# A change to a kernel

A Trainium2 kernel in Tile. Each change is traced through the code before it is run; then its result is given, and at the end why.

## The inputs

From the reference program:

~~~python
D_MODEL = 1024
BATCH = 1
SEQ = 512
DEPTH = 1
HEAD_DIM = 64
RWKV_WIDTH = D_MODEL // 2
MOBA_WIDTH = D_MODEL - RWKV_WIDTH
RWKV_HEADS = RWKV_WIDTH // HEAD_DIM
MOBA_HEADS = MOBA_WIDTH // HEAD_DIM
DECAY_RANK = 32
AAA_RANK = 32
GATE_RANK = 96
GN_EPS = 64e-5
L2_EPS = 1e-12
MOBA_BLOCK = 256
MOBA_TOPK = 3
Q_CHUNK = 128
N_GROUPS = 4
EXPERTS_PER_GROUP = 8
D_EXPERT = 256
EXPERT_TOPK = 2
LN_EPS = 1e-5
DEEPNORM_ALPHA = float((2 * DEPTH) ** 0.25)
DEEPNORM_BETA = float((8 * DEPTH) ** -0.25)
NEG_INF = -1e30
RWKV_SPLITS = (RWKV_WIDTH, RWKV_WIDTH, RWKV_WIDTH, DECAY_RANK, AAA_RANK, GATE_RANK)
MOBA_SPLITS = (MOBA_WIDTH, MOBA_WIDTH, MOBA_WIDTH)
RWKV_COLS = sum(RWKV_SPLITS)
IN_COLS = RWKV_COLS + sum(MOBA_SPLITS)
kernel_name = "rwkv7_moba_hier_moe_deepnorm"
_drawn_inputs = setup_inputs
def setup_inputs(seed: int = 0) -> dict:
    key = jax.random.key(seed)
    ks = jax.random.split(key, 32)
    f32 = jnp.float32
    D = D_MODEL
    nrm = lambda k, shape, s: jax.random.normal(k, shape, f32) * s
    return {
        "x": nrm(ks[0], (BATCH, SEQ, D), 1.0),
        "w_in": nrm(ks[1], (D, IN_COLS), D ** -0.5),
        "mu_shift": jax.random.uniform(ks[2], (RWKV_COLS,), f32),
        "w0": nrm(ks[3], (RWKV_WIDTH,), 0.5),
        "w_lora_up": nrm(ks[4], (DECAY_RANK, RWKV_WIDTH), 0.1 * DECAY_RANK ** -0.5),
        "a0": nrm(ks[5], (RWKV_WIDTH,), 0.1),
        "a_lora_up": nrm(ks[6], (AAA_RANK, RWKV_WIDTH), 0.1 * AAA_RANK ** -0.5),
        "g_lora_up": nrm(ks[7], (GATE_RANK, RWKV_WIDTH), GATE_RANK ** -0.5),
        "k_k": 0.85 + nrm(ks[8], (RWKV_WIDTH,), 0.05),
        "k_a": 1.0 + nrm(ks[9], (RWKV_WIDTH,), 0.05),
        "r_k": nrm(ks[10], (RWKV_HEADS, HEAD_DIM), 0.1),
        "gn_w": 1.0 + nrm(ks[11], (RWKV_WIDTH,), 0.01),
        "gn_b": nrm(ks[12], (RWKV_WIDTH,), 0.01),
        "w_out": nrm(ks[13], (D, D), DEEPNORM_BETA * D ** -0.5),
        "ln1_g": 1.0 + nrm(ks[14], (D,), 0.01),
        "ln1_b": nrm(ks[15], (D,), 0.01),
        "w_group": nrm(ks[16], (D, N_GROUPS), D ** -0.5),
        "b_group": nrm(ks[17], (N_GROUPS,), 0.01),
        "w_expert": nrm(ks[18], (D, N_GROUPS * EXPERTS_PER_GROUP), D ** -0.5),
        "b_expert": nrm(ks[19], (N_GROUPS * EXPERTS_PER_GROUP,), 0.01),
        "w1_exp": nrm(ks[20], (N_GROUPS, EXPERTS_PER_GROUP, D, D_EXPERT), D ** -0.5),
        "w3_exp": nrm(ks[21], (N_GROUPS, EXPERTS_PER_GROUP, D, D_EXPERT), D ** -0.5),
        "w2_exp": nrm(ks[22], (N_GROUPS, EXPERTS_PER_GROUP, D_EXPERT, D), DEEPNORM_BETA * D_EXPERT ** -0.5),
        "ln2_g": 1.0 + nrm(ks[23], (D,), 0.01),
        "ln2_b": nrm(ks[24], (D,), 0.01),
    }
def setup_inputs(seed=0):
    import zlib
    import numpy as np
    out = dict(_drawn_inputs(seed))
    spreads = {}
    factors = {'w_lora_up': 8.0,
     'a0': 3.434,
     'a_lora_up': 4.569,
     'k_k': 8.0,
     'k_a': 3.345,
     'gn_w': 8.0,
     'gn_b': 8.0,
     'ln1_g': 3.723,
     'ln1_b': 3.895,
     'b_group': 8.0,
     'b_expert': 6.824,
     'ln2_g': 5.815,
     'ln2_b': 5.697}
    for name, (base, spread) in spreads.items():
        noise = np.random.default_rng([zlib.crc32(name.encode()), seed]).standard_normal(out[name].shape)
        drawn = base * np.exp(spread * noise) if base else spread * noise
        out[name] = __import__('jax').numpy.asarray(drawn.astype(out[name].dtype))
    for name, factor in factors.items():
        out[name] = (out[name] * factor).astype(out[name].dtype)
    return out
~~~

## The kernel

This version passes the check below.

~~~python
from contextlib import ExitStack
import numpy as np
import concourse.bass as bass
import concourse.tile as tile
from concourse import mybir
from concourse._compat import with_exitstack
F32 = mybir.dt.float32
F32R = mybir.dt.float32r
BF = mybir.dt.bfloat16
I32 = mybir.dt.int32
AF = mybir.ActivationFunctionType
OP = mybir.AluOpType
AX = mybir.AxisListType
ALPHA = float(2.0 ** 0.25)
NEGC = float(np.exp(-0.5))
NE = 32
CAP = 64
BASE = 7416
XW = 2784
EARLY = [
    ("tri", 130), ("bdone", 128), ("i64", 64), ("m16d", 64), ("minc", 64),
    ("mstr", 128), ("m16", 128), ("m32", 128), ("d16", 16), ("bm16", 8), ("hsel", 4),
    ("sel", 15 * 128),
]
LATE = [("ident", 128), ("iota512", 512)]
MID = [("cen", 128), ("qs", 4), ("nsig", 8), ("tie", 8), ("idc", 12), ("iota64", 64), ("tris", 128), ("lim", 7)]
def const_array(which):
    p = np.arange(128)
    h, s = p // 64, p % 64
    c = {}
    tri = np.zeros((128, 2, 65), np.float32)
    for k in range(65):
        for cc in range(2):
            tri[:, cc, k] = (h == cc) * ((s < k).astype(np.float32) - (s < 32).astype(np.float32))
    c["tri"] = tri.reshape(128, 130)
    c["ident"] = np.eye(128)
    same = (h[:, None] == h[None, :]).astype(np.float32)
    c["bdone"] = same
    c["cen"] = np.eye(128) - same / 64.0
    t = np.arange(64)
    c["i64"] = (s[:, None] == t[None, :])
    c["m16d"] = (s[:, None] // 16 == t[None, :] // 16) & (s[:, None] < t[None, :])
    c["minc"] = s[:, None] <= t[None, :]
    c["mstr"] = same * (s[:, None] < s[None, :])
    c["m16"] = same * ((s[:, None] // 32 == s[None, :] // 32) & (s[:, None] % 32 < 16) & (s[None, :] % 32 >= 16))
    c["m32"] = same * ((s[:, None] < 32) & (s[None, :] >= 32))
    c["d16"] = (p[:, None] % 16 == np.arange(16)[None, :])
    c["bm16"] = (p[:, None] // 16 == np.arange(8)[None, :])
    hs = (h[:, None] == np.arange(2)[None, :]).astype(np.float32)
    c["hsel"] = np.concatenate([hs, hs / 64.0], 1)
    sel = np.zeros((128, 15, 128), np.float32)
    for sp in range(15):
        sel[:, sp, :] = p[:, None] == (16 * (p // 16) + sp)[None, :]
    c["sel"] = sel.reshape(128, -1)
    c["iota64"] = np.broadcast_to(np.arange(1, 65), (128, 64))
    c["iota512"] = np.broadcast_to(np.arange(512), (128, 512))
    c["idc"] = np.stack([np.stack([0 * p + i, p, 0 * p + 1], 1) for i in range(4)], 1)
    c["tie"] = np.broadcast_to(8 - np.arange(8), (128, 8))
    c["lim"] = np.broadcast_to(64 * np.arange(1, 8), (128, 7))
    hh = 2.0 ** (2 - np.arange(8))
    c["qs"] = 1.0 / hh[2 * np.arange(4)[None, :] + h[:, None]]
    c["nsig"] = np.broadcast_to(-0.125 * hh, (128, 8))
    c["tris"] = (p[:, None] < p[None, :])
    return np.concatenate([np.asarray(c[n], np.float32).reshape(128, w) for n, w in which], 1)
def bias_array():
    p = np.arange(128)[:, None]
    u = np.arange(512)[None, :] - 384
    return np.where(u > p, np.float32(-8e30), (u - p).astype(np.float32)).astype(np.float32)
PC = {n: i for i, n in enumerate(
    ["muG"] + [f"mu{q}{hp}" for hp in range(4) for q in "KRV"] + ["muA"]
    + [f"{q}{hp}" for q in ("kk", "ka", "rk", "a0", "gw", "gb") for hp in range(4)])}
NPC = len(PC)
class Arena:
    def __init__(self, t, n, off=0):
        self.t = t
        self.free_list = [(off, n)]
        self.used = {}
    def alloc(self, n):
        n = (n + 7) // 8 * 8
        for i, (o, m) in enumerate(self.free_list):
            if m >= n:
                self.free_list[i] = (o + n, m - n)
                if m == n:
                    self.free_list.pop(i)
                self.used[o] = n
                return o
        return None
    def free(self, o):
        n = self.used.pop(o)
        self.free_list.append((o, n))
        self.free_list.sort()
        m = []
        for a, b in self.free_list:
            if m and m[-1][0] + m[-1][1] == a:
                m[-1] = (m[-1][0], m[-1][1] + b)
            else:
                m.append((a, b))
        self.free_list = m
class Buf:
    def __init__(self, n, arenas):
        for a in arenas:
            o = a.alloc(n)
            if o is not None:
                self.A, self.o, self.n = a, o, n
                return
        raise MemoryError(f"{n} words: free {[a.free_list for a in arenas]}")
    @property
    def f(self):
        return self.A.t[:, self.o:self.o + self.n]
    @property
    def g(self):
        return self.f.bitcast(F32)
    @property
    def i(self):
        return self.f.bitcast(I32)
    @property
    def b(self):
        return self.A.t.bitcast(BF)[:, 2 * self.o:2 * (self.o + self.n)]
    def free(self):
        self.A.free(self.o)
def v3(ap, a):
    return ap.rearrange("p (a b) -> p a b", a=a)
def v4(ap, a, b):
    return ap.rearrange("p (a b c) -> p a b c", a=a, b=b)
IOTA = sum(w for n, w in MID[:[n for n, _ in MID].index("iota64")])
LAB, CUR = {}, [""]
@with_exitstack
def layer(ctx: ExitStack, tc: tile.TileContext, xT, xt, wb, wad, pc, wla, al, gl, cst, cst2, cst3, abias, wout,
          lnp, wr, br, wex, out, dbg=None):
    nc = tc.nc
    PE, V, S, P, SP = nc.tensor, nc.vector, nc.scalar, nc.gpsimd, nc.sync
    pool = ctx.enter_context(tc.tile_pool(name="sb", bufs=1))
    pps = ctx.enter_context(tc.tile_pool(name="ps", bufs=1, space=bass.MemoryType.PSUM))
    pdr = ctx.enter_context(tc.tile_pool(name="dr", bufs=1, space=bass.MemoryType.DRAM))
    base = Arena(pool.tile([128, BASE], F32, name="base"), BASE)
    B = [pps.tile([128, 512], F32, name=f"bank{i}") for i in range(8)]
    hdram = pdr.tile([512, 1024], F32, name="hdram")
    rot, serial = {}, {}
    lab = CUR
    def area(tag, dt=F32):
        n = {"a": 4096, "b": 2048, "x": XW}[tag[0]]
        k = serial[tag] = serial.get(tag, 0) + 1
        return Arena(pool.tile([128, n], dt, name=f"{tag}_{k}", tag=tag, bufs=1), n)
    def bank(ids):
        k = rot.get(ids, 0)
        rot[ids] = k + 1
        return B[ids[k % len(ids)]]
    def T(n, *where):
        return Buf(n, where or (base,))
    def note(ins):
        LAB[ins.ins.name] = lab[0]
        return ins
    def mm(o, l, r, start=True, stop=True):
        return note(PE.matmul(o, l, r, start=start, stop=stop, skip_group_check=True))
    def tp(o, i):
        return note(PE.transpose(o, i, late("ident")))
    def bc(ap, n):
        return ap[:, None, :].to_broadcast([128, n, ap.shape[1]])
    def rsqrt(y, x, t):
        V.tensor_scalar(t.bitcast(I32), x.bitcast(I32), 1, None, op0=OP.logical_shift_right)
        V.tensor_scalar(y.bitcast(I32), t.bitcast(I32), -1.0, float(0x5F3759DF), op0=OP.mult, op1=OP.add)
        for _ in range(3):
            V.tensor_tensor(t, y, y, op=OP.mult)
            V.scalar_tensor_tensor(t, t, -0.5, x, op0=OP.mult, op1=OP.mult)
            V.scalar_tensor_tensor(y, t, 1.5, y, op0=OP.add, op1=OP.mult)
    CE, CL, CM = (sum(w for _, w in q) for q in (EARLY, LATE, MID))
    HB = T(4096)
    Cl = T(CL)
    IDX, GT, NX, SUM, SML = T(32), T(16), T(8), T(8), T(48)
    Gl, SG = T(512), T(512)
    PCt, OM, HA, Cm = T(NPC), T(14), T(8), T(CM)
    H0 = Arena(base.t, 2048, HB.o)
    yo = [HB.f[:, 2048 + 512 * j:2560 + 512 * j] for j in range(4)]
    hb = v3(HB.f, 4)
    idf, idi = IDX.f[:, 0:16], IDX.i[:, 16:32]
    A = {i: area(f"a{i}", F32R if i < 2 else F32) for i in range(7)}
    BB = {i: area(f"b{i}", F32R if i < 2 else F32) for i in range(7)}
    XA = area("x")
    xraw = T(4096, A[3])
    xh, xl = T(4096, A[0]), T(4096, A[1])
    xr3 = v3(xraw.f, 8)
    Wad = T(256)
    SP.dma_start(Wad.f, wad)
    for q in range(4):
        SP.dma_start(xraw.f[:, q * 1024:(q + 1) * 1024], xT[:, q * 1024:(q + 1) * 1024])
    SP.dma_start(PCt.f, pc)
    order = [0, 1, 2, 3, 4, 5, 6] + [13, 14, 15, 16, 17, 18] + [7, 8, 9] + list(range(19, 25)) + [10, 11, 12]
    wseq = [wb[k] for k in order] + [wout[k] for k in range(8)]
    raws = [T(1024, BB[2]) for _ in range(2)]
    wsets = [(T(1024, BB[r]), T(1024, BB[r])) for r in range(2)]
    nload = [0]
    def load_w():
        k = nload[0]
        if k < len(wseq):
            SP.dma_start(raws[k % 2].f, wseq[k])
            nload[0] += 1
    load_w()
    Ce = T(CE, XA)
    offs = {}
    for which, buf in ((EARLY, Ce), (LATE, Cl), (MID, Cm)):
        o = 0
        for n, w in which:
            offs[n] = (buf, o, w)
            o += w
    def cc(n):
        buf, o, w = offs[n]
        return buf.f[:, o:o + w]
    late = cc
    DW, AD, Wla, Al = (T(512, A[2]) for _ in range(4))
    SP.dma_start(Wla.f[0:33], wla)
    SP.dma_start(Al.f, al)
    load_w()
    SP.dma_start(Ce.f, cst)
    SP.dma_start(Cl.f, cst2)
    SP.dma_start(Cm.f, cst3)
    SP.dma_start(Gl.f[0:96], gl)
    V.tensor_scalar(OM.f, PCt.f[:, 0:14], -1.0, 1.0, op0=OP.mult, op1=OP.add)
    def pcol(n):
        return PCt.f[:, PC[n]:PC[n] + 1]
    def omc(n):
        return OM.f[:, PC[n]:PC[n] + 1]
    V.tensor_scalar(HA.f[:, 0:4], PCt.f[:, PC["a00"]:PC["a00"] + 4], 0.5, None, op0=OP.mult)
    V.tensor_scalar(HA.f[:, 4:8], PCt.f[:, PC["ka0"]:PC["ka0"] + 4], 0.5, None, op0=OP.mult)
    PB = (0, 1)
    LB = (2, 3)
    lab[0] = "ad"
    psad = bank(LB)
    for k in range(8):
        g = k // 2
        mm(psad[32 * g:32 * g + 32, :], Wad.f[:, 32 * k:32 * k + 32], xr3[:, k, :], start=(k % 2 == 0), stop=(k % 2 == 1))
    for q in range(8):
        s = slice(q * 512, (q + 1) * 512)
        S.activation(xh.f[:, s], xraw.f[:, s], AF.Copy)
        V.tensor_tensor(xl.f[:, s], xraw.f[:, s], xh.g[:, s], op=OP.subtract)
    def shift_evac(ps, o, col):
        S.activation(o, ps, AF.Copy, scale=omc(col))
        V.scalar_tensor_tensor(o[:, 1:], ps[:, 0:511], pcol(col), o[:, 1:], op0=OP.mult, op1=OP.add)
    shift_evac(psad, AD.f, "muA")
    Wad.free()
    xh3, xl3 = v3(xh.f, 8), v3(xl.f, 8)
    nsplit = [0]
    def split_w(sets=None):
        k = nsplit[0]
        nsplit[0] += 1
        hi, lo = (sets or wsets)[k % 2]
        raw = raws[k % 2]
        S.activation(hi.f, raw.f, AF.Copy)
        P.tensor_tensor(lo.f, raw.f, hi.g, op=OP.subtract)
        load_w()
        return hi, lo
    def proj(ps):
        hi, lo = split_w()
        h3, l3 = v3(hi.f, 8), v3(lo.f, 8)
        for k in range(8):
            mm(ps, h3[:, k, :], xh3[:, k, :], start=(k == 0), stop=False)
            mm(ps, h3[:, k, :], xl3[:, k, :], start=False, stop=False)
            mm(ps, l3[:, k, :], xh3[:, k, :], start=False, stop=(k == 7))
    lab[0] = "G0"
    psg = bank(PB)
    proj(psg)
    G0 = T(512, A[4])
    shift_evac(psg, G0.f, "muG")
    S.activation(DW.f[0:32], G0.f[96:128], AF.Tanh)
    P.memset(DW.f[32:33], 1.0)
    S.activation(SG.f[0:96], G0.f[0:96], AF.Tanh, scale=0.5)
    P.tensor_scalar(SG.f[0:96], SG.f[0:96], 0.5, 0.5, op0=OP.mult, op1=OP.add)
    G0.free()
    xraw.free()
    st = {}
    fac = T(32)
    smls = [T(8), T(8)]
    CH = [(T(128), T(128)) for _ in range(2)]
    AX_ = {0: A[4], 1: BB[4], 2: A[4], 3: BB[4]}
    QK = [(T(512, A[5]), T(512, A[5])) for _ in range(4)]
    vt = T(2048, BB[6])
    def feat(hp):
        lab[0] = f"feat{hp}"
        d = st[hp] = {}
        c8 = lambda t: v3(t, 8)
        k, kks, kkn, k2, sig = (T(512, A[3]) for _ in range(5))
        E, Ei = T(520, A[3]), T(520, A[3])
        th = T(512, A[2])
        AR, BKt = d["AR"], d["BK"] = T(1024, AX_[hp]), T(1024, AX_[hp])
        Vt, bv = d["V"], d["bv"] = T(512, A[4]), T(512, A[4])
        sig3 = v3(sig.f, 4)
        ar = c8(AR.f)
        E3, Ei3 = v3(E.f, 8), v3(Ei.f, 8)
        ps = bank(LB)
        for i in range(4):
            mm(ps[:, 128 * i:128 * i + 128], DW.f[0:33, 128 * i:128 * i + 128], Wla.f[0:33, 128 * hp:128 * hp + 128])
        S.activation(sig.f, ps, AF.Tanh, scale=0.5)
        P.tensor_scalar(sig.f, sig.f, 0.5, 0.5, op0=OP.mult, op1=OP.add)
        ps = bank(LB)
        mm(ps, Al.f[:, 128 * hp:128 * hp + 128], AD.f)
        S.activation(th.f, ps, AF.Tanh, bias=HA.f[:, hp:hp + 1], scale=0.5)
        ps = bank(PB)
        proj(ps)
        shift_evac(ps, k.f, f"muK{hp}")
        S.activation(kks.f, k.f, AF.Square, scale=pcol(f"kk{hp}"))
        pn = bank(LB)
        for i in range(4):
            mm(pn[:, 2 * i:2 * i + 2], kks.f[:, 128 * i:128 * i + 128], cc("hsel")[:, 0:2], start=(i == 0))
        nx = T(24)
        V.tensor_scalar(nx.f[:, 0:8], pn[:, 0:8], 1e-24, None, op0=OP.max)
        rsqrt(nx.f[:, 8:16], nx.f[:, 0:8], nx.f[:, 16:24])
        pi = bank(LB)
        for i in range(4):
            for h in range(2):
                mm(pi[64 * h:64 * h + 64, 128 * i:128 * i + 128],
                   nx.f[:, 8 + 2 * i + h:9 + 2 * i + h].to_broadcast([128, 64]), late("ident"), start=(i == 0))
        nx.free()
        V.scalar_tensor_tensor(kkn.f, k.f, pcol(f"kk{hp}"), pi, op0=OP.mult, op1=OP.mult)
        for q in range(2):
            pe = bank(LB)
            for i in range(2):
                mm(pe[:, 130 * i:130 * i + 130], sig3[:, 2 * q + i, :], cc("tri"))
            S.activation(E.f[:, 260 * q:260 * q + 260], pe[:, 0:260], AF.Exp, scale=-NEGC)
            S.activation(Ei.f[:, 260 * q:260 * q + 260], pe[:, 0:260], AF.Exp, scale=NEGC)
        V.scalar_tensor_tensor(ar[:, :, 0:64], c8(kkn.f), -1.0, E3[:, :, 0:64], op0=OP.mult, op1=OP.mult)
        V.scalar_tensor_tensor(kkn.f, th.f, 1.0, kkn.f, op0=OP.add, op1=OP.mult)
        P.tensor_scalar(k2.f, th.f, -1.0, HA.f[:, 4 + hp:5 + hp], op0=OP.add, op1=OP.mult)
        V.scalar_tensor_tensor(k2.f, k2.f, 1.0, k.f, op0=OP.add, op1=OP.mult)
        V.scalar_tensor_tensor(c8(BKt.f[:, 0:512]), c8(kkn.f), 0.5, Ei3[:, :, 1:65], op0=OP.mult, op1=OP.mult)
        P.tensor_tensor(c8(BKt.f[:, 512:1024]), c8(k2.f), Ei3[:, :, 1:65], op=OP.mult)
        V.tensor_tensor(fac.f[:, 8 * hp:8 * hp + 7], E3[:, 0:7, 64], Ei3[:, 1:8, 0], op=OP.mult)
        ps = bank(PB)
        proj(ps)
        r = kks
        shift_evac(ps, r.f, f"muR{hp}")
        P.tensor_tensor(ar[:, :, 64:128], c8(r.f), E3[:, :, 1:65], op=OP.mult)
        V.scalar_tensor_tensor(r.f, r.f, pcol(f"rk{hp}"), k2.f, op0=OP.mult, op1=OP.mult)
        ps = bank(PB)
        proj(ps)
        shift_evac(ps, Vt.f, f"muV{hp}")
        pn = bank(LB)
        mm(pn, cc("bdone"), r.f)
        V.tensor_tensor(bv.f, pn, Vt.f, op=OP.mult)
        P.tensor_scalar(bv.f, bv.f, pcol(f"gb{hp}"), None, op0=OP.add)
        for t in (k, kks, kkn, k2, E, Ei, sig, th):
            t.free()
    def attn_qk(m):
        lab[0] = f"qk{m}"
        ps = bank(PB)
        proj(ps)
        S.activation(QK[m][0].f, ps, AF.Copy, scale=cc("qs")[:, m:m + 1])
        ps = bank(PB)
        proj(ps)
        V.tensor_copy(QK[m][1].f, ps)
        ps = bank(PB)
        proj(ps)
        vf = T(512, A[2])
        S.activation(vf.f, ps, AF.Copy)
        pt = bank(LB)
        for j in range(4):
            tp(pt[:, 128 * j:128 * j + 128], vf.f[:, 128 * j:128 * j + 128])
        S.activation(v3(vt.f, 4)[:, :, 128 * m:128 * m + 128], v3(pt, 4), AF.Copy)
        vf.free()
    def attn(i):
        n = 128 * (i + 1)
        po = B[1]
        for m in range(4):
            lab[0] = f"att{i}"
            q, k = QK[m]
            sml = smls[m % 2].f
            mx, nm, sm, ri = (sml[:, 2 * j:2 * j + 2] for j in range(4))
            scs = SC[m % 2]
            for h in range(2):
                hs = slice(64 * h, 64 * h + 64)
                ps = B[2 + h]
                mm(ps[:, 0:n], q.f[hs, 128 * i:128 * i + 128], k.f[hs, 0:n])
                V.tensor_tensor_reduce(scs[h].f[:, 0:n], ps[:, 0:n], DT.f[:, 512 - n:512], 1.0, -3e38,
                                       op0=OP.add, op1=OP.max, accum_out=mx[:, h:h + 1])
            V.tensor_tensor(nm, mx, cc("nsig")[:, 2 * m:2 * m + 2], op=OP.mult)
            for h in range(2):
                S.activation(scs[h].f[:, 0:n], scs[h].f[:, 0:n], AF.Exp, bias=nm[:, h:h + 1],
                             scale=0.125 * 2.0 ** (2 - 2 * m - h), accum_out=sm[:, h:h + 1])
            V.reciprocal(ri, sm)
            for h in range(2):
                P.tensor_scalar(scs[h].f[:, 0:n], scs[h].f[:, 0:n], ri[:, h:h + 1], None, op0=OP.mult)
                pp = B[0]
                for j in range(i + 1):
                    tp(pp[:, 128 * j:128 * j + 128], scs[h].f[:, 128 * j:128 * j + 128])
                S.activation(PT[h].f[:, 0:n], pp[:, 0:n], AF.Copy)
            for j in range(i + 1):
                for h in range(2):
                    mm(po[64 * h:64 * h + 64, 128 * m:128 * m + 128],
                       v3(vt.f, 4)[:, j, 128 * m + 64 * h:128 * m + 64 * h + 64], PT[h].f[:, 128 * j:128 * j + 128],
                       start=(j == 0 and m == 0), stop=(j == i))
        y_h, y_l = YB[i % 2]
        S.activation(y_h.f, po, AF.Copy)
        V.tensor_tensor(y_l.f, po, y_h.g, op=OP.subtract)
    def pre(hp, W, RB):
        lab[0] = f"pre{hp}"
        d = st[hp]
        AR, Vt = v3(d["AR"].f, 8), v3(d["V"].f, 8)
        BD = [T(1024, *W) for _ in range(2)]
        bd = [v3(t.f, 8) for t in BD]
        for w in range(2):
            P.memset(bd[w][0:64, :, 64:128], 0.0)
            P.memset(bd[w][64:128, :, 0:64], 0.0)
            src = v3(d["BK"].f[:, 512 * w:512 * w + 512], 8)
            for h in range(2):
                q = slice(64 * h, 64 * h + 64)
                S.activation(bd[w][q, :, q], src[q], AF.Copy)
        T16, T32, RB_, KB_, VB, RH = (T(1024, *W) for _ in range(6))
        AkT = T(1024, *W)
        t16, t32, arb, ark, vb, rh, akt = (v3(t.f, 8) for t in (T16, T32, RB_, KB_, VB, RH, AkT))
        Tc, z, zt = T(128, *W), T(128, *W), T(128, *W)
        tc3, z3, zt3 = (v3(t.f, 8) for t in (Tc, z, zt))
        pr = T(256, *W)
        P.memset(vb[0:64, :, 64:128], 0.0)
        P.memset(vb[64:128, :, 0:64], 0.0)
        for g in range(2):
            cs = slice(4 * g, 4 * g + 4)
            pa, pk = bank(RB), bank(RB)
            pa4, pk4 = v3(pa, 4), v3(pk, 4)
            for c in range(4):
                mm(pa4[:, c, :], bd[0][:, 4 * g + c, :], AR[:, 4 * g + c, :])
            for c in range(4):
                mm(pk4[:, c, :], bd[1][:, 4 * g + c, :], AR[:, 4 * g + c, :])
            V.tensor_tensor(v3(pr.f, 4), pa4[:, :, 0:64], bc(cc("m16d"), 4), op=OP.mult)
            V.tensor_reduce(tc3[:, cs, :], pr.f.rearrange("p (c q t) -> p c t q", c=4, q=4), axis=AX.X, op=OP.add)
            for dst, src, m in ((t16, pa4, "m16"), (t32, pa4, "m32"), (akt, pk4, "mstr")):
                V.tensor_tensor(dst[:, cs, :].rearrange("p c (h t) -> p c h t", h=2),
                                src[:, :, None, 0:64].to_broadcast([128, 4, 2, 64]),
                                cc(m).rearrange("p (h t) -> p h t", h=2)[:, None].to_broadcast([128, 4, 2, 64]),
                                op=OP.mult)
            V.tensor_tensor(arb[:, cs, 0:64], pa4[:, :, 64:128], bc(cc("minc"), 4), op=OP.mult)
            V.tensor_tensor(ark[:, cs, 0:64], pk4[:, :, 64:128], bc(cc("minc"), 4), op=OP.mult)
        V.tensor_copy(z3, bc(cc("d16"), 8))
        sel = v3(cc("sel"), 15)
        for s in range(15):
            if s % 4 == 0:
                psl = bank(RB)
            o = v3(psl, 4)[:, s % 4, :]
            mm(o, sel[:, s, :], Tc.f)
            o3 = v3(o, 8)
            V.tensor_tensor(zt3[:, :, s + 1:], o3[:, :, s + 1:], z3[:, :, s:s + 1].to_broadcast([128, 8, 15 - s]), op=OP.mult)
            V.tensor_tensor(z3[:, :, s + 1:], z3[:, :, s + 1:], zt3[:, :, s + 1:], op=OP.add)
        for g in range(2):
            cs = slice(4 * g, 4 * g + 4)
            for src, dst in ((bd[0], arb), (bd[1], ark)):
                pt = bank(RB)
                for c in range(4):
                    tp(v3(pt, 4)[:, c, :], src[:, 4 * g + c, :])
                S.activation(dst[0:64, cs, 64:128], v3(pt, 4)[0:64, :, 0:64], AF.Copy)
                V.tensor_copy(dst[64:128, cs, 64:128], v3(pt, 4)[64:128, :, 64:128])
            for wh in range(2):
                pt = bank(RB)
                for c in range(4):
                    src = AR[:, 4 * g + c, 0:64] if wh == 0 else Vt[:, 4 * g + c, :]
                    tp(v3(pt, 4)[0:64, c, :], src)
                pt4 = v3(pt, 4)
                if wh == 0:
                    S.activation(rh[0:64, cs, 0:64], pt4[0:64, :, 0:64], AF.Copy)
                    V.tensor_copy(rh[64:128, cs, 0:64], pt4[0:64, :, 64:128])
                else:
                    S.activation(vb[0:64, cs, 0:64], pt4[0:64, :, 0:64], AF.Copy)
                    V.tensor_copy(vb[64:128, cs, 64:128], pt4[0:64, :, 64:128])
            pv = bank(RB)
            for c in range(4):
                mm(v3(pv, 4)[:, c, :], akt[:, 4 * g + c, :], vb[:, 4 * g + c, :])
            S.activation(rh[0:64, cs, 64:128], v3(pv, 4)[0:64, :, 0:64], AF.Copy)
            V.tensor_copy(rh[64:128, cs, 64:128], v3(pv, 4)[64:128, :, 64:128])
        for t in (AkT, pr, zt, Tc, *BD):
            t.free()
        qg, oh = AR, v3(d["BK"].f, 8)
        bufs, G = [], []
        for g in range(2):
            cs = slice(4 * g, 4 * g + 4)
            Z, X, Y, WB = T(512, *W), T(512, *W), T(512, *W), T(1024, *W)
            bufs += [Z, X, Y, WB]
            P.tensor_tensor(Z.f.rearrange("p (c q t) -> p c q t", c=4, q=8),
                            z3[:, cs, None, :].to_broadcast([128, 4, 8, 16]),
                            cc("bm16")[:, None, :, None].to_broadcast([128, 4, 8, 16]), op=OP.mult)
            wb5 = WB.f.rearrange("p (c w h j) -> p c w h j", c=4, w=2, h=2)
            P.memset(wb5[0:64, :, :, 1, :], 0.0)
            P.memset(wb5[64:128, :, :, 0, :], 0.0)
            G.append((g, cs, Z, X, Y, v3(Z.f, 4), v3(X.f, 4), v3(Y.f, 4), wb5, v4(WB.f, 4, 2)))
        def both(banks, work, evac):
            for g, cs, Z, X, Y, z4, x4, y4, wb5, w4 in G:
                ps = B[RB[banks[g]]]
                for c in range(4):
                    work(v3(ps, 4)[:, c, :], c, 4 * g + c, z4[:, c, :], x4[:, c, :], y4[:, c, :])
                evac(ps, g, Z, X, Y)
        def copy(g, o, i):
            if g == 0:
                S.activation(o, i, AF.Copy)
            else:
                V.tensor_copy(o, i)
        both((0, 1), lambda o, c, k, z, x, y: tp(o, z), lambda ps, g, Z, X, Y: copy(g, X.f, ps))
        both((2, 0), lambda o, c, k, z, x, y: mm(o, t16[:, k, :], x), lambda ps, g, Z, X, Y: copy(g, Y.f, ps))
        both((1, 2), lambda o, c, k, z, x, y: mm(o, y, z),
             lambda ps, g, Z, X, Y: V.tensor_tensor(Z.f, ps, Z.f, op=OP.add))
        both((0, 1), lambda o, c, k, z, x, y: mm(o, z, rh[:, k, :], start=(c == 0), stop=False),
             lambda ps, g, Z, X, Y: copy(g, X.f, ps))
        both((2, 2), lambda o, c, k, z, x, y: mm(o, t32[:, k, :], x), lambda ps, g, Z, X, Y: copy(g, Y.f, ps))
        both((0, 1), lambda o, c, k, z, x, y: mm(o, z, y, start=False), lambda *a: None)
        for g, cs, Z, X, Y, z4, x4, y4, wb5, w4 in G:
            p14 = B[RB[g]].rearrange("p (c w j) -> p c w j", c=4, w=2)
            S.activation(wb5[0:64, :, :, 0, :], p14[0:64], AF.Copy)
            V.tensor_copy(wb5[64:128, :, :, 1, :], p14[64:128])
        for g, cs, Z, X, Y, z4, x4, y4, wb5, w4 in G:
            pq, po = (B[RB[2]], B[RB[0]]) if g == 0 else (B[RB[1]], B[RB[2]])
            for c in range(4):
                mm(v3(pq, 4)[:, c, :], w4[:, c, 0, :], arb[:, 4 * g + c, :])
            for c in range(4):
                mm(v3(po, 4)[:, c, :], w4[:, c, 1, :], arb[:, 4 * g + c, :], stop=False)
                mm(v3(po, 4)[:, c, :], vb[:, 4 * g + c, :], ark[:, 4 * g + c, :], start=False)
            V.tensor_tensor(qg[:, cs, 64:128], v3(pq, 4)[:, :, 0:64], AR[:, cs, 64:128], op=OP.add)
            V.tensor_tensor(qg[:, cs, 0:64], v3(pq, 4)[:, :, 64:128], bc(cc("i64"), 4), op=OP.add)
            S.activation(oh[:, cs, :], v3(po, 4), AF.Copy)
        for t in bufs + [z, T16, T32, RB_, KB_, VB, RH]:
            t.free()
        d["V"].free()
    def chain(hp, cb):
        lab[0] = f"chain{hp}"
        d = st[hp]
        qg, oh = v3(d["AR"].f, 8), v3(d["BK"].f, 8)
        Y = yo[hp]
        ST, SB_ = CH[hp % 2]
        P.memset(SB_.f, 0.0)
        P.tensor_copy(Y[:, 0:64], oh[:, 0, 0:64])
        for h in range(2):
            q = slice(64 * h, 64 * h + 64)
            P.tensor_copy(SB_.f[q, q], oh[q, 0, 64:128])
        for c in range(1, 8):
            ps = bank(cb)
            tp(ps[:, 128:256], SB_.f)
            S.activation(ST.f, ps[:, 128:256], AF.Copy, scale=fac.f[:, 8 * hp + c - 1:8 * hp + c])
            mm(ps[:, 0:128], ST.f, qg[:, c, :])
            if c < 7:
                for h in range(2):
                    q = slice(64 * h, 64 * h + 64)
                    V.tensor_tensor(SB_.f[q, q], ps[q, 0:64], oh[q, c, 64:128], op=OP.add)
            V.tensor_tensor(Y[:, 64 * c:64 * c + 64], ps[:, 64:128], oh[:, c, 0:64], op=OP.add)
        for t in (d["AR"], d["BK"]):
            t.free()
    def gnorm(hp, GB):
        lab[0] = f"gn{hp}"
        d = st[hp]
        Y = yo[hp]
        yc, sq = T(512, A[4], BB[4]), T(512, A[4], BB[4])
        pcn = bank(GB)
        mm(pcn, cc("cen"), Y)
        S.activation(sq.f, pcn, AF.Square)
        S.activation(yc.f, pcn, AF.Copy)
        pv = bank(GB)
        for i in range(4):
            mm(pv[:, 2 * i:2 * i + 2], sq.f[:, 128 * i:128 * i + 128], cc("hsel")[:, 2:4], start=(i == 0))
        nx = T(24)
        V.tensor_scalar(nx.f[:, 0:8], pv[:, 0:8], 64e-5, None, op0=OP.add)
        rsqrt(nx.f[:, 8:16], nx.f[:, 0:8], nx.f[:, 16:24])
        pi = bank(GB)
        for i in range(4):
            for h in range(2):
                mm(pi[64 * h:64 * h + 64, 128 * i:128 * i + 128],
                   nx.f[:, 8 + 2 * i + h:9 + 2 * i + h].to_broadcast([128, 64]), late("ident"), start=(i == 0))
        nx.free()
        V.scalar_tensor_tensor(yc.f, yc.f, pcol(f"gw{hp}"), pi, op0=OP.mult, op1=OP.mult)
        P.tensor_tensor(yc.f, yc.f, d["bv"].f, op=OP.add)
        pg = bank(GB)
        mm(pg, Gl.f[0:96, 128 * hp:128 * hp + 128], SG.f[0:96])
        V.tensor_tensor(Y, yc.f, pg, op=OP.mult)
        for t in (yc, sq, d["bv"]):
            t.free()
    RB = (4, 5, 6)
    CB_, GB = (7,), LB
    W = (A[6], BB[3], BB[5], H0, A[2])
    feat(0)
    pre(0, W, RB)
    chain(0, CB_)
    for j in range(1, 4):
        if j > 1:
            attn_qk(2 * j - 4)
            attn_qk(2 * j - 3)
        feat(j)
        gnorm(j - 1, GB)
        pre(j, W, RB)
        chain(j, CB_)
    for t in (DW, AD, Wla, Al):
        t.free()
    SC = [[T(512, A[3]) for _ in range(2)] for _ in range(2)]
    PT = [T(512, A[3]) for _ in range(2)]
    DT = T(512, A[3])
    SP.dma_start(DT.f, abias)
    A[2] = area("a2", F32R)
    YB = [(T(512, A[2]), T(512, A[2])) for _ in range(2)]
    attn(3)
    attn(2)
    gnorm(3, (6, 7))
    LNP = T(2048, BB[3])
    for j in range(2):
        SP.dma_start(LNP.f[:, 1024 * j:1024 * j + 1024], lnp[j:j + 1, :].to_broadcast([128, 1024]))
    P.tensor_scalar(LNP.f[:, 0:1024], LNP.f[:, 0:1024], -0.125, None, op0=OP.mult)
    lab[0] = "split"
    for t in (xh, xl, *wsets[0], *wsets[1]):
        t.free()
    yh, yl = ([T(512, BB[0], BB[1]) for _ in range(4)] for _ in range(2))
    WO = [(T(1024, A[0], A[1]), T(1024, A[0], A[1])) for _ in range(4)]
    def split_o(f):
        w = WO[f]
        split_w([w, w])
    for f in range(4):
        split_o(f)
        S.activation(yh[f].f, yo[f], AF.Copy)
        V.tensor_tensor(yl[f].f, yo[f], yh[f].g, op=OP.subtract)
    for i in range(4):
        SP.dma_start(hb[:, i, :], xt[:, 1024 * i:1024 * i + 1024])
    def oproj(ps, fs, yy, ns):
        for f in fs:
            y_h, y_l = yy(f)
            first, last = f == fs[0], f == fs[-1]
            mm(ps, y_h, WO[f][0].f[:, ns], start=first, stop=False)
            mm(ps, y_h, WO[f][1].f[:, ns], start=False, stop=False)
            mm(ps, y_l, WO[f][0].f[:, ns], start=False, stop=last)
    lab[0] = "opa"
    for i in range(4):
        for n in range(2):
            ps = bank((4, 5))
            ns = slice(512 * n, 512 * n + 512)
            oproj(ps, range(4), lambda f: (yh[f].f[:, 128 * i:128 * i + 128], yl[f].f[:, 128 * i:128 * i + 128]), ns)
            V.scalar_tensor_tensor(hb[:, i, ns], hb[:, i, ns], ALPHA, ps, op0=OP.mult, op1=OP.add)
    A[6], A[4] = area("a6", F32R), area("a4", F32R)
    WO += [(T(1024, A[6], A[4]), T(1024, A[6], A[4])) for _ in range(4)]
    for f in range(4, 8):
        split_o(f)
    for t in (Ce, Gl, SG, fac, *CH[0], *CH[1]):
        t.free()
    GA = [T(1024)]
    P.memset(GA[0].f, 0.0)
    SA, SB = [0, 1, 3, 5, 2, 4, 6], [4, 0, 1, 3, 2, 5]
    wa_, wb_ = {}, {}
    def load_a(e, ids):
        wa_[e] = area(f"a{ids[e % len(ids)]}").t
        lab[0] = f"La{e}"
        SP.dma_start(wa_[e], wex[e, :, 0:4096])
    def load_b(e, ids, eng=SP):
        wb_[e] = area(f"b{ids[e % len(ids)]}").t
        lab[0] = f"Lb{e}"
        return eng.dma_start(wb_[e], wex[e, :, 4096:6144])
    for e in range(2):
        load_a(e, SA)
        load_b(e, SB)
    load_a(2, SA)
    WR, BR, CBt = T(288), T(36), T(128)
    SP.dma_start(WR.f, wr)
    SP.dma_start(BR.f, br[0:1, :].to_broadcast([128, 36]))
    onesb, trisb = CBt.b[:, 0:128], CBt.b[:, 128:256]
    P.memset(onesb, 1.0)
    P.tensor_copy(trisb, late("tris"))
    Mb = T(64)
    mb = v3(Mb.b, 4)
    SMs = [T(400, BB[5]), T(400, BB[5])]
    HTr, rrs = T(1024, BB[5]), [T(80, BB[5]) for _ in range(2)]
    BB[2] = area("b2")
    OHt, LT = [T(256, BB[2]) for _ in range(2)], T(1024, BB[2])
    so = [0, 0]
    def small(n):
        o = so[0]
        so[0] += n
        return SMs[so[1]].f[:, o:o + n]
    def lnorm(src, dst, g, b, sums=None, tmp=None):
        x, y, t = small(4), small(4), small(4)
        if sums is None:
            mv, stt = small(2), small(12)
            for n in range(2):
                V.bn_stats(stt[:, 6 * n:6 * n + 6], src[:, 512 * n:512 * n + 512])
            V.bn_aggr(mv, stt)
            mean = mv[:, 0:1]
            V.tensor_scalar(x[:, 0:1], mv[:, 1:2], 1e-5, None, op0=OP.add)
        else:
            mv = small(4)
            mean, neg, var = mv[:, 0:1], mv[:, 1:2], mv[:, 2:3]
            V.tensor_scalar(neg, sums[:, 0:1], sums[:, 1:2], -1.0 / 1024, op0=OP.add, op1=OP.mult)
            S.activation(tmp, src, AF.Square, bias=neg, accum_out=var)
            V.tensor_scalar(mean, neg, -1.0, None, op0=OP.mult)
            V.tensor_scalar(x[:, 0:1], var, 1.0 / 1024, 1e-5, op0=OP.mult, op1=OP.add)
        V.tensor_scalar(y[:, 0:1].bitcast(I32), x[:, 0:1].bitcast(I32), -0.5, float(0x5F3759DF), op0=OP.mult, op1=OP.add)
        P.tensor_scalar(x[:, 1:2], x[:, 0:1], 0.25, None, op0=OP.mult)
        P.tensor_scalar(x[:, 2:3], x[:, 0:1], 0.0625, None, op0=OP.mult)
        for q in range(3):
            y0, t0 = y[:, q:q + 1], t[:, q:q + 1]
            V.tensor_scalar(t0, y0, y0, x[:, q:q + 1], op0=OP.mult, op1=OP.mult)
            V.scalar_tensor_tensor(y[:, q + 1:q + 2], t0, -3.0, y0, op0=OP.add, op1=OP.mult)
        for n in range(2):
            ns = slice(512 * n, 512 * n + 512)
            if sums is not None and n == 1:
                V.tensor_tensor(mv[:, 3:4], neg, y[:, 3:4], op=OP.mult)
                S.activation(dst[:, ns], src[:, ns], AF.Identity, bias=mv[:, 3:4], scale=y[:, 3:4])
                V.tensor_tensor(dst[:, ns], dst[:, ns], g[:, ns], op=OP.mult)
                P.tensor_tensor(dst[:, ns], dst[:, ns], b[:, ns], op=OP.add)
            else:
                V.scalar_tensor_tensor(dst[:, ns], src[:, ns], mean, g[:, ns], op0=OP.subtract, op1=OP.mult)
                V.scalar_tensor_tensor(dst[:, ns], dst[:, ns], y[:, 3:4], b[:, ns], op0=OP.mult, op1=OP.add)
    tab = B[7]
    tie = late("tie")
    rdram = pdr.tile([128, 320], F32, name="rdram")
    def slots_of(i, rr, buf, iota):
        oh_ = buf.b
        V.tensor_tensor(v3(oh_, 8), iota[:, None, :].to_broadcast([128, 8, 64]),
                        rr[:, 0:8, None].to_broadcast([128, 8, 64]), op=OP.is_equal)
        rt = v4(rr.bitcast(BF)[:, 16:160], 4, 4)
        for q in range(4):
            mm(v3(tab[:, 36 * q:36 * q + 36], 4), oh_[:, 128 * q:128 * q + 128], rt[:, :, q, :],
               start=(i == 3 and q == 0), stop=(i == 0))
    def read_table(TB):
        lab[0] = "table"
        V.tensor_copy(TB.f.rearrange("p (g q j) -> p q g j", g=4, q=4), tab[:, 0:144].rearrange("p (q g j) -> p q g j", q=4, g=4))
        tb4 = v4(TB.f, 16, 3)
        V.scalar_tensor_tensor(idf, tb4[:, :, 0, 0], 128.0, tb4[:, :, 0, 1], op0=OP.mult, op1=OP.add)
        V.scalar_tensor_tensor(idf, tb4[:, :, 0, 2], -4096.0, idf, op0=OP.mult, op1=OP.add)
        V.tensor_scalar(idf, idf, 4096.0, None, op0=OP.add)
        V.tensor_copy(idi, idf)
        for e in range(2):
            q = slice(64 * e, 64 * e + 64)
            V.tensor_reduce(GT.f[q], tb4[q, :, 1 + e, :], axis=AX.X, op=OP.add)
    def route(i):
        so[:] = [0, i % 2]
        lab[0] = f"wo{i}"
        y_h, y_l = (v3(t.f, 4) for t in YB[i % 2])
        for n in range(2):
            ps = bank((4, 5))
            ns = slice(512 * n, 512 * n + 512)
            oproj(ps, range(4, 8), lambda f: (y_h[:, f - 4, :], y_l[:, f - 4, :]), ns)
            V.scalar_tensor_tensor(hb[:, i, ns], hb[:, i, ns], 1.0, ps, op0=OP.mult, op1=OP.add,
                                   accum_out=SUM.f[:, 2 * i + n:2 * i + n + 1])
        h = hb[:, i, :]
        lnorm(h, h, LNP.f[:, 0:1024], LNP.f[:, 1024:2048], SUM.f[:, 2 * i:2 * i + 2] if i else None, LT.f)
        S.dma_start(hdram[128 * i:128 * i + 128, :], h)
        lab[0] = f"route{i}"
        HT = HTr
        for n in range(2):
            pt = B[6] if i or n == 0 else B[0]
            for k in range(4):
                tp(v3(pt, 4)[:, k, :], h[:, 512 * n + 128 * k:512 * n + 128 * k + 128])
            S.activation(HT.f[:, 512 * n:512 * n + 512], pt, AF.Copy)
        pl = bank((6,))
        for k in range(8):
            mm(pl[:, 0:36], v3(HT.f, 8)[:, k, :], v3(WR.f, 8)[:, k, :], start=(k == 0), stop=(k == 7))
        lg = small(36)
        V.tensor_tensor(lg, pl[:, 0:36], BR.f, op=OP.add)
        def first(src, n):
            m, o = small(1), small(n)
            V.tensor_reduce(m, src, axis=AX.X, op=OP.max)
            V.scalar_tensor_tensor(o, src, m, tie[:, 0:n], op0=OP.is_equal, op1=OP.mult)
            m2 = small(1)
            V.tensor_reduce(m2, o, axis=AX.X, op=OP.max)
            V.tensor_scalar(o, o, m2, None, op0=OP.is_equal)
            return m, o
        gm, og = first(lg[:, 0:4], 4)
        ngm, gs, ex4 = small(1), small(1), small(4)
        V.tensor_scalar(ngm, gm, -1.0, None, op0=OP.mult)
        S.activation(ex4, lg[:, 0:4], AF.Exp, bias=ngm, accum_out=gs)
        V.reciprocal(gs, gs)
        pr = small(32)
        og48 = og[:, :, None].to_broadcast([128, 4, 8])
        V.tensor_tensor(v3(pr, 4), v3(lg[:, 4:36], 4), og48, op=OP.mult)
        le = small(8)
        V.tensor_reduce(le, pr.rearrange("p (g e) -> p e g", g=4), axis=AX.X, op=OP.add)
        m1, o1 = first(le, 8)
        le2 = small(8)
        V.scalar_tensor_tensor(le2, o1, -1e30, le, op0=OP.mult, op1=OP.add)
        _, o2 = first(le2, 8)
        V.tensor_tensor(o1, o1, o2, op=OP.add)
        nm1, es, ex8 = small(1), small(1), small(8)
        V.tensor_scalar(nm1, m1, -1.0, None, op0=OP.mult)
        S.activation(ex8, le, AF.Exp, bias=nm1)
        V.tensor_tensor(ex8, ex8, o1, op=OP.mult)
        V.tensor_reduce(es, ex8, axis=AX.X, op=OP.add)
        V.reciprocal(es, es)
        V.tensor_scalar(ex8, ex8, es, gs, op0=OP.mult, op1=OP.mult)
        V.tensor_tensor(v3(mb[:, i, :], 4), og48, o1[:, None, :].to_broadcast([128, 4, 8]), op=OP.mult)
        g32 = small(32)
        V.tensor_tensor(v3(g32, 4), og48, ex8[:, None, :].to_broadcast([128, 4, 8]), op=OP.mult)
        prk = bank((6,))
        for j in range(3, i, -1):
            mm(prk[:, 0:32], onesb, mb[:, j, :], start=(j == 3), stop=False)
        mm(prk[:, 0:32], trisb, mb[:, i, :], start=(i == 3))
        rr = rrs[i % 2]
        r1, r8 = small(32), rr.f[:, 0:8]
        V.scalar_tensor_tensor(r1, prk[:, 0:32], 1.0, mb[:, i, :], op0=OP.add, op1=OP.mult)
        V.tensor_reduce(r8, r1.rearrange("p (g e) -> p e g", g=4), axis=AX.X, op=OP.add)
        rt = v4(rr.b[:, 16:160], 16, 3)
        P.tensor_tensor(rt[:, :, 0, :].rearrange("p (g q) j -> p g q j", g=4),
                        og[:, :, None, None].to_broadcast([128, 4, 4, 3]),
                        cc("idc")[:, None, None, 3 * i:3 * i + 3].to_broadcast([128, 4, 4, 3]), op=OP.mult)
        gg = v3(g32, 16)
        for q in range(3):
            P.tensor_copy(rt[:, :, 1:3, q], gg)
            if q < 2:
                P.tensor_tensor(gg, gg, rt[:, :, 1:3, q], op=OP.subtract)
        S.dma_start(rdram[:, 80 * i:80 * i + 80], rr.f)
        slots_of(i, rr.f, OHt[i % 2], late("iota64"))
    route(3)
    attn(1)
    route(2)
    attn(0)
    route(1)
    route(0)
    cnt = bank((6,))
    for j in range(4):
        mm(cnt[:, 0:32], onesb, mb[:, j, :], start=(j == 0), stop=(j == 3))
    so[:] = [0, 0]
    mc, over = small(1), small(8)
    V.tensor_reduce(mc, cnt[:, 0:32], axis=AX.X, op=OP.max)
    V.tensor_scalar(over[:, 0:7], late("lim"), mc, None, op0=OP.is_lt)
    V.tensor_reduce(mc, over[:, 0:7], axis=AX.X, op=OP.add)
    V.tensor_copy(NX.i[:, 0:1], mc)
    TB = T(144)
    read_table(TB)
    TB.free()
    for e in range(3, 7):
        load_a(e, SA)
    load_b(2, SB)
    load_b(3, SB)
    for t in (WR, BR, Mb, CBt, Cm, PCt, OM, HA, *smls):
        t.free()
    BB[6] = area("b6")
    GA += [T(1024, BB[6]) for _ in range(2)]
    for g in GA[1:]:
        P.memset(g.f, 0.0)
    HT, hd, hdT = T(1024), T(256), T(256)
    XA = area("x", F32R)
    YH, YL, OT = [T(512, XA) for _ in range(2)], [T(512, XA) for _ in range(2)], T(512, XA)
    def gather(p):
        lab[0] = f"g{p}"
        return P.indirect_dma_start(out=GA[p % 3].f, out_offset=None, in_=hdram,
                             in_offset=bass.IndirectOffsetOnAxis(ap=idi[:, p:p + 1], axis=0),
                             bounds_check=511, oob_is_err=False)
    def experts(sa, sb, ready):
        na, nb = len(sa), len(sb)
        if not ready:
            for e in range(na):
                load_a(e, sa)
                if e < nb:
                    load_b(e, sb)
        def rows(p):
            lab[0] = f"moe{p}"
            for n in range(2):
                pt = bank((1, 2))
                for k in range(4):
                    tp(v3(pt, 4)[:, k, :], GA[p % 3].f[:, 512 * n + 128 * k:512 * n + 128 * k + 128])
                S.activation(HT.f[:, 512 * n:512 * n + 512], pt, AF.Copy)
        def combine(p):
            lab[0] = f"cb_{p}"
            for i in range(4):
                for n in range(2):
                    ns = slice(512 * n, 512 * n + 512)
                    pc_ = bank((6, 7))
                    mm(pc_, OT.f[:, 128 * i:128 * i + 128], YH[n].f, stop=False)
                    mm(pc_, OT.f[:, 128 * i:128 * i + 128], YL[n].f, start=False)
                    V.scalar_tensor_tensor(hb[:, i, ns], hb[:, i, ns], ALPHA if ready and p == 0 else 1.0, pc_,
                                           op0=OP.mult, op1=OP.add,
                                           accum_out=SUM.f[:, 2 * i + n:2 * i + n + 1] if p == 15 else None)
        gather(0)
        g1 = gather(1)
        if ready:
            for e in (4, 5):
                tc.add_manual_dep(load_b(e, SB, P).ins, g1.ins.name, mybir.DependencyInfo(
                    mybir.DependencyClass.NoSync, mybir.DependencyReason.DATA), reason="rows first")
        gather(2)
        rows(0)
        gather(3)
        for p in range(16):
            lab[0] = f"h13_{p}"
            ph = B[0]
            ht = v3(HT.f, 8)
            for k in range(8):
                for e in range(2):
                    mm(ph[64 * e:64 * e + 64, :], ht[:, k, 64 * e:64 * e + 64],
                       wa_[2 * p + e][:, 512 * k:512 * k + 512], start=(k == 0), stop=(k == 7))
            if ready and p == 13:
                L2.append(area(f"a{SA[4]}"))
                G2 = T(2048, L2[0])
                for j in range(2):
                    SP.dma_start(G2.f[:, 1024 * j:1024 * j + 1024], lnp[2 + j:3 + j, :].to_broadcast([128, 1024]))
                P.tensor_scalar(G2.f[:, 0:1024], G2.f[:, 0:1024], -0.125, None, op0=OP.mult)
                L2.append(G2)
            for e in range(2 * p + na, min(2 * p + na + 2, NE)):
                load_a(e, sa)
            S.activation(hd.f, ph[:, 0:256], AF.Silu)
            V.scalar_tensor_tensor(hd.f, ph[:, 256:512], GT.f[:, p:p + 1], hd.f, op0=OP.mult, op1=OP.mult)
            if p > 0:
                combine(p - 1)
            lab[0] = f"y_{p}"
            V.tensor_scalar(OT.f, late("iota512"), idf[:, p:p + 1], None, op0=OP.is_equal)
            pt = B[3]
            for f in range(2):
                tp(pt[:, 128 * f:128 * f + 128], hd.f[:, 128 * f:128 * f + 128])
            S.activation(hdT.f, pt[:, 0:256], AF.Copy)
            for n in range(2):
                if n == 1 and p + 1 < 16:
                    rows(p + 1)
                    if p + 4 < 16:
                        gather(p + 4)
                    lab[0] = f"y_{p}"
                py = bank((4, 5))
                for f in range(2):
                    for e in range(2):
                        mm(py[64 * e:64 * e + 64, :], hdT.f[:, 128 * f + 64 * e:128 * f + 64 * e + 64],
                           wb_[2 * p + e][:, 1024 * f + 512 * n:1024 * f + 512 * n + 512],
                           start=(f == 0), stop=(f == 1))
                S.activation(YH[n].f, py, AF.Copy)
                V.tensor_tensor(YL[n].f, py, YH[n].g, op=OP.subtract)
            for e in range(2 * p + nb, min(2 * p + nb + 2, NE)):
                load_b(e, sb)
        combine(15)
    def finish():
        for i in range(4):
            lab[0] = f"ln{i}"
            so[:] = [24 * (i % 2), 0]
            o = o2[i % 2]
            lnorm(hb[:, i, :], o.f, G2.f[:, 0:1024], G2.f[:, 1024:2048], SUM.f[:, 2 * i:2 * i + 2], o.f)
            SP.dma_start(out[128 * i:128 * i + 128, :], o.f)
    SMs = [SML]
    L2 = []
    experts(SA, SB, True)
    G2, o2 = L2[1], [T(1024, L2[0]) for _ in range(2)]
    finish()
    _, (nv,) = nc.values_load_multi_w_load_instructions(NX.i[0:1, 0:1], min_val=0, max_val=7)
    with tc.For_i(0, nv, 1):
        L6 = area(f"b{SB[0]}")
        RQ, OHB, IO = T(320, L6), T(256, L6), T(64, L6)
        SP.dma_start(RQ.f, rdram)
        SP.dma_start(IO.f, cst3[:, IOTA:IOTA + 64])
        rq = v3(RQ.f, 4)
        V.tensor_scalar(rq[:, :, 0:8], rq[:, :, 0:8], -float(CAP), None, op0=OP.add)
        SP.dma_start(rdram, RQ.f)
        for i in range(3, -1, -1):
            slots_of(i, rq[:, i, :], OHB, IO.f)
        read_table(T(144, L6))
        experts(SA[:4] + SA[5:], SB, False)
        finish()
def prep(i):
    a = lambda n: np.asarray(i[n])
    x = a("x")[0]
    w = a("w_in")
    blk = lambda c: w[:, c].reshape(8, 128, -1).transpose(1, 0, 2).reshape(128, -1)
    ar = np.arange
    cols = [np.concatenate([ar(1600, 1696), ar(1536, 1568)])]
    for hp in range(4):
        cols += [ar(512 + 128 * hp, 640 + 128 * hp), ar(128 * hp, 128 * hp + 128), ar(1024 + 128 * hp, 1152 + 128 * hp)]
    for m in range(4):
        cols += [ar(128 * m + c, 128 * m + c + 128) for c in (1696, 2208, 2720)]
    mu = a("mu_shift")
    d = {}
    d["xT"] = x.T.reshape(8, 128, 512).transpose(1, 0, 2).reshape(128, 4096)
    d["xt"] = x.reshape(4, 128, 1024).transpose(1, 0, 2).reshape(128, 4096)
    d["wb"] = np.stack([blk(c) for c in cols])
    d["wad"] = blk(ar(1568, 1600))
    pc = np.zeros((128, NPC), np.float32)
    pc[:, PC["muG"]] = mu[cols[0]]
    pc[:, PC["muA"]] = np.tile(mu[1568:1600], 4)
    for hp in range(4):
        s = slice(128 * hp, 128 * hp + 128)
        for j, q in enumerate("KRV"):
            pc[:, PC[f"mu{q}{hp}"]] = mu[cols[1 + 3 * hp + j]]
        for q, n in (("kk", "k_k"), ("ka", "k_a"), ("rk", "r_k"), ("a0", "a0"), ("gw", "gn_w"), ("gb", "gn_b")):
            pc[:, PC[f"{q}{hp}"]] = a(n).reshape(-1)[s]
    d["pc"] = pc
    d["wla"] = np.concatenate([a("w_lora_up"), a("w0")[None]])
    d["al"] = np.tile(a("a_lora_up"), (4, 1))
    d["gl"] = a("g_lora_up")
    d["cst"] = const_array(EARLY)
    d["cst2"] = const_array(LATE)
    d["cst3"] = const_array(MID)
    d["abias"] = bias_array()
    d["wout"] = a("w_out").reshape(8, 128, 1024)
    d["lnp"] = np.stack([a(n) for n in ("ln1_g", "ln1_b", "ln2_g", "ln2_b")])
    d["wr"] = np.concatenate([a("w_group"), a("w_expert")], 1).reshape(8, 128, 36).transpose(1, 0, 2).reshape(128, 288)
    d["br"] = np.concatenate([a("b_group"), a("b_expert")])[None]
    w1, w3, w2 = (a(n).reshape((32,) + a(n).shape[2:]) for n in ("w1_exp", "w3_exp", "w2_exp"))
    w13 = np.concatenate([w1, w3], 2).reshape(32, 8, 128, 512).transpose(0, 2, 1, 3).reshape(32, 128, 4096)
    d["wex"] = np.concatenate([w13, w2.reshape(32, 2, 128, 1024).transpose(0, 2, 1, 3).reshape(32, 128, 2048)], 2)
    return {k: np.ascontiguousarray(v) for k, v in d.items()}
def kernel(**inputs):
    import concourse.bacc as _bacc
    from concourse.bass_utils import run_bass_kernel_spmd as _run
    nc = _bacc.Bacc("TRN2", target_bir_lowering=False, num_devices=1)
    arrays, args = {}, []
    for name, v in prep(inputs).items():
        arrays[f"in_{name}"] = v
        args.append(nc.dram_tensor(f"in_{name}", v.shape, mybir.dt.from_np(v.dtype), kind="ExternalInput").ap())
    args.append(nc.dram_tensor("out_0", (512, 1024), F32, kind="ExternalOutput").ap())
    with tile.TileContext(nc) as tc:
        layer(tc, *args)
    r = _run(nc, [arrays], core_ids=[0])
    return r.results[0]["out_0"].reshape(1, 512, 1024)
~~~

## The check

Each version is built for the chip and then run in the instruction-level simulator with its race detector on. The run must end, and the outputs must be finite and agree with the reference within bounds. A version can fail by a data race, a semaphore race, a deadlock, NaN or inf, wrong values, a read of memory that it has not written, or a refusal by the build. The simulator fills memory that was never written with NaN and refuses most reads of bytes that still belong to an earlier tile. Tile gives a tile its slot at its first write; tiles of one tag take their slots in the order in which the code first writes them, while other ready work may be reordered; a deadlock over slots is found when the kernel is built. The race detector takes semaphore waits and drains, with what follows from them, as order. Queue order serves between TensorE's matmuls and transposes, except in the row-tile case below; on another engine it does not order a compute instruction's write after an earlier compute instruction's read, whatever the distance. It also counts as data races, when nothing orders them, two engines on one PSUM bank and 32-partition quadrant, reads included; two matmuls from different row tiles of one tiling mode into one bank and quadrant; and two Pool instructions in which different Q7 cores both read or both write the same 16 partitions, the cores being counted from each operand's start partition. A wait on an engine's compute instruction covers its earlier compute instructions. Most reads of SBUF or PSUM bytes last written under another tensor's name are refused, padding included.

## Change 1, to the kernel above

~~~diff
--- before.py
+++ after.py
@@ -907,16 +907,17 @@
                 load_b(e, sb)
         combine(15)
     def finish():
+        L3 = area(f"a{SA[5]}")
         for i in range(4):
             lab[0] = f"ln{i}"
             so[:] = [24 * (i % 2), 0]
-            o = o2[i % 2]
+            o = T(1024, L3)
             lnorm(hb[:, i, :], o.f, G2.f[:, 0:1024], G2.f[:, 1024:2048], SUM.f[:, 2 * i:2 * i + 2], o.f)
             SP.dma_start(out[128 * i:128 * i + 128, :], o.f)
     SMs = [SML]
     L2 = []
     experts(SA, SB, True)
-    G2, o2 = L2[1], [T(1024, L2[0]) for _ in range(2)]
+    G2 = L2[1]
     finish()
     _, (nv,) = nc.values_load_multi_w_load_instructions(NX.i[0:1, 0:1], min_val=0, max_val=7)
     with tc.For_i(0, nv, 1):
@@ -930,7 +931,7 @@
         for i in range(3, -1, -1):
             slots_of(i, rq[:, i, :], OHB, IO.f)
         read_table(T(144, L6))
-        experts(SA[:4] + SA[5:], SB, False)
+        experts(SA[:4] + SA[6:], SB, False)
         finish()
 def prep(i):
     a = lambda n: np.asarray(i[n])
~~~

### Trace

1. Hunks, in order.
 - `finish()` gains `L3 = area(f"a{SA[5]}")`, a 4096-word tile of tag a4. Each trip now takes `o = T(1024, L3)` in place of `o2[i % 2]`.
 - The line `G2, o2 = L2[1], [...]` becomes `G2 = L2[1]`, so 2048 words of the a2 tile stay unused.
 - The call inside `tc.For_i` passes `SA[:4] + SA[6:]` in place of `SA[:4] + SA[5:]`. That changes tags a*, `na`, and every loop bound derived from `na`.

2. Does L3 fit? `SA = [0, 1, 3, 5, 2, 4, 6]`, so `SA[5]` is 4. Four allocations of 1024 words come to 4096, and Arena a4 holds exactly 4096. The four trips use offsets 0, 1024, 2048 and 3072. The growth in SBUF is zero because the tag already exists with that size. This closes on `n = {"a": 4096, ...}`.

3. Is a4 free when the first `finish()` writes L3? In the ready pass, expert e takes index e % 7. Index 5 gets e = 5, 12, 19, 26. Expert 26 is read at p = 13 through `wa_[2 * p + e]`. Expert 33 does not exist, as `min(2 * p + na + 2, NE)` stops at 32. L3's first write, the Square into `o.f`, comes after `combine(15)` in the code, and the release of expert 26's tile hangs on matmuls of p = 13. No wait runs backwards. Closed.

4. Are the new `o` operands written before they are read? With `sums` given, `S.activation(tmp, src, AF.Square, ...)` fills all 1024 columns. Both halves of `dst` are then written before `SP.dma_start(out[...], o.f)`. The engines and memory are as before, and each trip has its own columns. Closed.

5. The loop's w13 loads: the list is [0, 1, 3, 5, 6], `na` = 5. Tags a2 (G2) and a4 (L3) are left out, which suits G2 surviving across trips.
 - Before p = 0, experts 0 to 4 are loaded.
 - p = 0 loads 5 and 6, on the tags of experts 0 and 1, just read.
 - p = 1 loads 7 and 8, on those of 2 and 3.
 - p = 7 loads 19 and 20, on the tags of 14 and 15.
 - p = 13 loads 31 alone, on the tag of 26.
 Every `wa_` has its load before its use, odd `na` included. Closed for w13.

6. The loop's w2 loads: `nb` = len(SB) = 6. The prologue is `for e in range(na): load_a(e, sa)` with `if e < nb: load_b(e, sb)` inside it. With `na` = 5 this loads b for experts 0, 1, 2, 3, 4 only. The refill is `for e in range(2 * p + nb, min(2 * p + nb + 2, NE))`: p = 0 gives 6 and 7, p = 1 gives 8 and 9, p = 12 gives 30 and 31. Who loads expert 5's w2? Nobody in this call. With the old list `na` was 6, and the prologue reached e = 5.

7. What does p = 2 read? `wb_[2 * p + e]` with e = 1 is `wb_[5]`. The dictionary lives in `layer`, so there is no KeyError. It still holds the tile that the ready pass made by `load_b(5, SB, P)`, tag b5 (`SB[5]` = 5), with `bufs=1`. That tag was later given to experts 11, 17, 23 and 29.

8. What follows for slots? Tile releases a tile only after all its accessors. The matmuls in the loop body now belong to the accessors of the first pass's expert-5 tile. Expert 11's tile has the same tag and a single slot, so its first write, the load issued at p = 2 of the ready pass (2·2 + 6 = 10, then 11), must wait for that release. Expert 11's w2 is read by the ready pass at p = 5, which precedes `finish()` and the loop. The loop's read comes after those in the code, and the loop is a separate control block behind them. The load waits for a reader that stands behind the load's own consumers: a cycle.

9. Does the runtime count `nv` matter? The body is traced once whatever `nv` is, and slots are assigned when the kernel is built. Even with no overflowing expert and zero trips, the cycle exists. A stale read in the simulator would need the build to get through first.

10. Remaining places: `gather`, `combine` and `SUM` are untouched. `L6` on tag b4 precedes the loop's `load_b(0)`, which takes the same tag after `read_table`, as the order of code has it. G2 stays on a2, which the loop's list avoids. Nothing further arises.

11. Weighing: the L3 move itself is sound. The shorter list makes `na` smaller than `nb`, which drops the load of expert 5's w2 and stretches an old b5 tile's life past four successors in its one slot. The forecast is a deadlock over slots found at the build, on every schedule. A refused stale read is the lesser possibility.

Verdict before the run: it deadlocks (chance of passing: 4 in 100).

### Result

The version deadlocked.

~~~text
DeadlockException: Deadlock detected!
Tile b5_3_3582 (needed by I-3583, InstDMACopy from kernel.py::641) is waiting for a slot of tag 'b5' of pool 'sb' (bufs=1); all of that tag's slots are held by b5_2_3353.
Tile b2_5_3817 (needed by I-3818, InstDMACopy from kernel.py::641) is waiting for a slot of tag 'b2' of pool 'sb' (bufs=1); all of that tag's slots are held by b2_4_3580.
Tile b4_5_3896 (needed by I-3897, InstDMACopy from kernel.py::641) is waiting for a slot of tag 'b4' of pool 'sb' (bufs=1); all of that tag's slots are held by b4_4_3659.
Tile b0_5_3898 (needed by I-3899, InstDMACopy from kernel.py::641) is waiting for a slot of tag 'b0' of pool 'sb' (bufs=1); all of that tag's slots are held by b0_4_3661.
Tile b1_5_3975 (needed by I-3976, InstDMACopy from kernel.py::641) is waiting for a slot of tag 'b1' of pool 'sb' (bufs=1); all of that tag's slots are held by b1_4_3738.
Tile b3_5_3977 (needed by I-3978, InstDMACopy from kernel.py::641) is waiting for a slot of tag 'b3' of pool 'sb' (bufs=1); all of that tag's slots are held by b3_4_3740.
Tile a2_6_4074 (needed by I-4075, InstDMACopy from kernel.py::637) is waiting for a slot of tag 'a2' of pool 'sb' (bufs=1); all of that tag's slots are held by a2_5_3760.
Tile a4_6_4076 (needed by I-4077, InstDMACopy from kernel.py::637) is waiting for a slot of tag 'a4' of pool 'sb' (bufs=1); all of that tag's slots are held by a4_5_3837.
Tile a6_6_4153 (needed by I-4154, InstDMACopy from kernel.py::637) is waiting for a slot of tag 'a6' of pool 'sb' (bufs=1); all of that tag's slots are held by a6_5_3839.
Tile a0_6_4155 (needed by I-4156, InstDMACopy from kernel.py::637) is waiting for a slot of tag 'a0' of pool 'sb' (bufs=1); all of that tag's slots are held by a0_5_3916.
Tile a1_6_4232 (needed by I-4233, InstDMACopy from kernel.py::637) is waiting for a slot of tag 'a1' of pool 'sb' (bufs=1); all of that tag's slots are held by a1_5_3918.
[cut]
~~~

## Trying a fix

Step 8 found it: b5_2_3353 is expert 5's ready-pass tile, and b5_3_3582, expert 11's, waits for it. The other printed waits, with the list cut, fit knock-on delays. The prologue must load w2 up to nb, independently of na = 5; the shorter list itself can stay.

~~~diff
--- before.py
+++ after.py
@@ -832,6 +832,7 @@
         na, nb = len(sa), len(sb)
         if not ready:
-            for e in range(na):
-                load_a(e, sa)
+            for e in range(max(na, nb)):
+                if e < na:
+                    load_a(e, sa)
                 if e < nb:
                     load_b(e, sb)
~~~

The loop now loads w13 for experts 0 to 4 and w2 for 0 to 5; p = 0 continues with 5, 6 and 6, 7. So wb_[5] is renewed inside the body and b5_2 is released after p = 2 of the ready pass. No space is added. Expert 29's b5 tile is last read at p = 14, before the new load. The remaining risk is the a4 tile L3, first hidden by this deadlock, but its predecessor ends at p = 13 and its four 1024-word buffers fit. Chance of passing: 93 in 100.

The patched version passed the check.

The pass confirms that loading expert 5's w2 in the loop body removes the slot deadlock; the patched version was not run on a chip. The patch cures the fault and gives up nothing of the change: the five-tag list and `L3` stay. Two separate prologue loops, one over `na` and one over `nb`, would make the same loads; that form was not run. The `L3` hunk passed only together with the rest.

## Why change 1 failed

The rule that decides the case is Tile's release: a tile gives up its slot only after all its accessors, and an accessor traced in the `For_i` body counts, although it stands behind the whole ready pass. In the kernel before the change, `SA[:4] + SA[5:]` had six entries, equal to `nb`, so the prologue's single bound covered both lists.

On a chip. The build stops while the instructions are being ordered, so no program exists and nothing reaches a chip.

The trace in hindsight. Steps 6 to 8 decided it, and they hold. The result settles step 9: the fault appears at the build, without regard to `nv`, and the stale read held as the lesser possibility was not reached. Step 11's judgement that the `L3` move is sound agrees with the patched version, which keeps it and passes. The runs showed no second fault.

To carry over. When a change shortens one of two tag lists that share a prologue loop, check that the prologue's bound still covers the longer list up to where its refill begins. A dictionary entry left from an earlier pass hides the missing load and stretches the old tile's life in its single slot.
